# A change to a kernel

A Trainium2 kernel in raw Bass. Each change is traced through the code before it is run; then its result is given, and at the end why.

## The inputs

From the reference program:

~~~python
D_MODEL = 1024
BATCH = 1
SEQ = 512
DEPTH = 2
DEC_BATCH = 8
DEC_SEQ = 4
PAST_LEN = 2048
PAGE_SIZE = 128
SSM_GROUP = 16
N_GROUPS = D_MODEL // SSM_GROUP
SSM_STATE = 64
HEAD_DIM = 64
N_HEADS = D_MODEL // HEAD_DIM
N_KV_HEADS = 4
Q_PER_KV = N_HEADS // N_KV_HEADS
WINDOW = 128
NUM_BUCKETS = 32
MAX_DISTANCE = 128
D_FF = ((8 * D_MODEL // 3 + 127) // 128) * 128
CONV_WIDTH = 3
PLE_DIM = 256
N_A_LAYERS = DEPTH // 2
N_B_LAYERS = DEPTH - N_A_LAYERS
EPS = 1e-6
kernel_name = 'yoco_s5_swa_sink_convffn_step'
~~~

The reference program's inputs, by name, type and shape:

~~~text
x_prompt: float32 [1, 512, 1024]
x_sample: float32 [8, 4, 1024]
state_ssm_re: float32 [1, 8, 64, 64]
state_ssm_im: float32 [1, 8, 64, 64]
state_ffn_conv: float32 [2, 8, 2, 5632]
cache_k_win: float32 [8, 128, 4, 64]
cache_v_win: float32 [8, 128, 4, 64]
p_prompt: float32 [2, 1, 512, 256]
p_sample: float32 [2, 8, 4, 256]
g_mix: float32 [2, 1024]
g_ffn: float32 [2, 1024]
g_ple: float32 [2, 1024]
ssm_lam_re: float32 [1, 64, 64]
ssm_lam_im: float32 [1, 64, 64]
ssm_log_dt: float32 [1, 64]
ssm_b_re: float32 [1, 64, 64, 16]
ssm_b_im: float32 [1, 64, 64, 16]
ssm_c_re: float32 [1, 64, 16, 64]
ssm_c_im: float32 [1, 64, 16, 64]
ssm_d: float32 [1, 1024]
w_glu: float32 [1, 1024, 2048]
b_glu: float32 [1, 2048]
g_kv: float32 [1024]
w_k: float32 [1024, 256]
w_v: float32 [1024, 256]
k_norm: float32 [64]
w_q: float32 [1, 1024, 1024]
q_norm: float32 [1, 64]
sinks: float32 [1, 16]
w_o: float32 [1, 1024, 1024]
rel_bias: float32 [32, 16]
w_up: float32 [2, 1024, 5632]
conv_w: float32 [2, 3, 5632]
conv_b: float32 [2, 5632]
w_down: float32 [2, 2816, 1024]
w_ple_in: float32 [2, 256, 1024]
w_ple_gate: float32 [2, 1024, 1024]
~~~

## The kernel

This version passes the check below. Parts that the changes do not touch are left out, as marked.

~~~python
import math
from contextlib import ExitStack
import numpy as np
import concourse.bass as bass
from concourse import mybir
F32 = mybir.dt.float32
F32R = mybir.dt.float32r
I32 = mybir.dt.int32
ALU = mybir.AluOpType
ACT = mybir.ActivationFunctionType
AX_X = mybir.AxisListType.X
P = 128
D = 1024
KC = D // P
SEQ = 512
NSEQ = 8
STEPS = 4
NTOK = SEQ + NSEQ * STEPS
HT = NTOK // 2
HP = SEQ // 2
HS_ = HT - HP
NBLK = SEQ // STEPS
HB = HT // STEPS
HPB = HP // STEPS
NCOL = NTOK // STEPS
PAIRS = 32
FQ = 4
CG = 16
FF = 2816
FC = FF // P
EXT = 2 + SEQ + NSEQ * (2 + STEPS)
# ... lines 32 to 38 left out
NBUCK = 32
MAXD = 128
PLE = 256
SLOT = 11
EPS = 1e-6
NEG = -1.0e30
BW = 384
# ... lines 46 to 52 stand in the diff
    c[:, C_ID:C_ID + P] = np.eye(P, dtype=np.float32)
    for x in range(BW):
        d = BW - P - 1 - x
        if 0 <= d <= WIN:
            half = NBUCK // 2
            if d < half:
                b = d
# ... lines 60 to 69 left out
    for row in range(P):
        c[row, C_BM + 32 + row // STEPS % RQ] = 1.0
# ... lines 72 to 76 left out
        self.eng, self.sem, self.base, self.k, self.i, self.per = eng, sem, 0, 0, None, 0
    def link(self, ins):
        self.k += 1
        ins.then_inc(self.sem, 1)
        at = self.base + self.k
        self.eng.wait_ge(self.sem, at if self.i is None else self.i * self.per + at)
# ... lines 83 to 89 left out
def build(nc, x_prompt, x_sample, state_ssm_re, state_ssm_im, state_ffn_conv, cache_k_win, cache_v_win,
# ... lines 91 to 95 left out
    with ExitStack() as ctx:
# ... lines 97 to 114 left out
        def sem(name):
            name, _ = shared(name)
            if name not in sems:
                sems[name] = ctx.enter_context(nc.semaphore(name))
            return sems[name]
        def before(name):
            return shared(name)[1]
        base = (nc.sbuf_base + 31) // 32 * 32
        room = (nc.sbuf_usable_end - base) // 32 * 32
        ctx.enter_context(nc.sbuf_tensor("arena", [P, room // 4 - 8], F32))
# ... lines 125 to 133 left out
        H = perm("H", [P, KC, NTOK])
        n_at = perm.at
        NH = perm("NH", [P, KC, NTOK], F32R)
        nl_at = perm.at
        NL = perm("NL", [P, KC, NTOK], F32R)
        RAW = perm("RAW", [P, 2, SLOT, P])
        SPL = perm("SPL", [P, 2, 2, SLOT, P], F32R)
        WK = perm("WK", [P, 4, WKW])
        RSTD = perm("RSTD", [P, NTOK])
# ... lines 143 to 145 left out
        VEC = perm("VEC", [P, V_N])
# ... lines 147 to 150 left out
        TT = RSTD
        SQ = WK[:, 0, 0:NTOK]
        NT = [WK[:, 1, 0:NTOK], WK[:, 2, 0:NTOK]]
        SG = WK[:, 3, 0:NTOK]
        U = nc.alloc_sbuf_tensor_at("U", [P, KC, NTOK], F32, offset=n_at)
        PC = nc.alloc_sbuf_tensor_at("PC", [P, KC, NTOK], F32, offset=nl_at)
        ph1 = Region(perm.at)
        EROT = ph1("EROT", [P, 2, PAIRS, NBLK])
        CAC = ph1("CAC", [P, 5, 2, PAIRS, CG])
        H0 = ph1("H0", [P, 2, NSEQ, PAIRS])
        VSM = ph1("VSM", [P, 2, NSEQ, PAIRS])
        FS = ph1("FS", [P, 2, PAIRS])
# ... lines 163 to 175 stand in the diff
        T1 = WK[:, 2:4, :].rearrange("p a b -> p (a b)")[:, 0:2 * FQ * NBLK]
        YT, ZT = WK[:, 0, 0:NTOK], WK[:, 1, 0:NTOK]
        XS = nc.alloc_sbuf_tensor_at("XS", [P, 5, D], F32, offset=xs_at)
        stg = Region(max(xs_room, xs_at + 5 * D * 4))
        LAMS = stg("LAMS", [64, P])
        VECS = stg("VECS", [V_N, P])
        CPS = stg("CPS", [88, 4, P])
        CS_ = stg("CSTG", [P, 2, 4, P])
# ... lines 184 to 190 stand in the diff
        AH = ff("AH", [P, FC, NTOK], F32R)
        AL = ff("AL", [P, FC, NTOK], F32R)
        PTH = ff("PTH", [P, 2, NTOK], F32R)
        PTL = ff("PTL", [P, 2, NTOK], F32R)
        CSP = ff("CSP", [P, 2 * FC, 2 * NSEQ])
        CT = ff("CT", [P, 2 * FC, 18])
        fst = Region(perm.at)
# ... lines 198 to 202 left out
        FSO = nc.alloc_sbuf_tensor_at("FSO", [PAIRS, 2, P], F32, offset=xs_at)
# ... lines 204 to 206 left out
        QN = at("QN", [P, KC, NTOK])
        KN = at("KN", [P, 2, NTOK])
        VT = at("VT", [P, 2, NTOK])
# ... lines 210 to 232 left out
        ACC = ctx.enter_context(nc.psum_tensor("ACC", [P, 4, 512], F32))
        SS = ctx.enter_context(nc.psum_tensor("SS", [P, 2, 512], F32))
        MI = ctx.enter_context(nc.psum_tensor("MI", [P, 2, 512], F32))
# ... lines 236 to 250 left out
        def _(sp):
            LOAD = [sem("load0"), sem("load1")]
            with nc.allow_non_contiguous_dma(reason="64 small elements"):
                sp.dma_start(IDN[:], consts[:, C_ID:C_ID + P]).then_inc(sem("const_in"), 16)
                sp.dma_start(SEL[:], consts[0:2, C_SEL:C_SEL + P]).then_inc(sem("const_in"), 16)
                sp.dma_start(LAMS[0:32, :], ssm_lam_re[0].rearrange("(q a) s -> q (a s)", a=2)).then_inc(sem("lam_in"), 16)
                sp.dma_start(LAMS[32:64, :], ssm_lam_im[0].rearrange("(q a) s -> q (a s)", a=2)).then_inc(sem("lam_in"), 16)
                sp.dma_start(LD2[:], ssm_log_dt[0].rearrange("(q a) -> a q", a=2)).then_inc(sem("lam_in"), 16)
            for r, src in enumerate((ssm_b_re, ssm_b_im)):
                sp.dma_start(BC[:, r], src[0].rearrange("(q a) s c -> (a s) q c", a=2)).then_inc(sem("b_in"), 16)
            for r, src in enumerate((ssm_c_re, ssm_c_im)):
                for t in range(4):
                    for a in range(2):
                        sp.dma_start(CS_[:, r, t, 64 * a:64 * a + 64],
                                     src[0].rearrange("(t q a) c s -> t a q c s", t=4, a=2)[t, a]).then_inc(sem("c_in"), 16)
            for b in range(4):
                sp.dma_start(XS[:, b, :], x_prompt[0, P * b:P * b + P, :]).then_inc(sem("x_in"), 16)
            sp.dma_start(XS[0:32, 4, :], x_sample.rearrange("b t d -> (b t) d")).then_inc(sem("x_in"), 16)
            for at0, src in ((V_GMIX, g_mix), (V_GFFN, g_ffn), (V_GPLE, g_ple)):
                sp.dma_start(VECS[at0:at0 + 16, :], src.rearrange("l (c p) -> (l c) p", p=P)).then_inc(sem("vec_in"), 16)
            sp.dma_start(VECS[V_GKV:V_GKV + 8, :], g_kv.rearrange("(c p) -> c p", p=P)).then_inc(sem("vec_in"), 16)
            sp.dma_start(VECS[V_D:V_D + 8, :], ssm_d.rearrange("l (c p) -> (l c) p", p=P)).then_inc(sem("vec_in"), 16)
            sp.dma_start(VECS[V_BGLU:V_BGLU + 16, :], b_glu.rearrange("l (c p) -> (l c) p", p=P)).then_inc(sem("vec_in"), 16)
            for row, src in ((V_KN, k_norm.rearrange("(a d) -> a d", a=1)), (V_QN, q_norm)):
                for a in range(2):
                    sp.dma_start(VECS[row:row + 1, 64 * a:64 * a + 64], src).then_inc(sem("vec_in"), 16)
            for r, src in enumerate((state_ssm_re, state_ssm_im)):
                for hf in range(2):
                    sp.dma_start(STS[:, r, hf, :],
                                 src[0].rearrange("b (h q a) s -> h b q (a s)", h=2, a=2)[hf]).then_inc(sem("st_in"), 16)
            for l in range(2):
                sp.dma_start(CPS[0:44, 2 * l, :], conv_b[l].rearrange("(c p) -> c p", p=P)).then_inc(sem("cp_in"), 16)
                sp.dma_start(CPS[44:88, 2 * l, :], conv_w[l, 0].rearrange("(c p) -> c p", p=P)).then_inc(sem("cp_in"), 16)
                sp.dma_start(CPS[0:44, 2 * l + 1, :], conv_w[l, 1].rearrange("(c p) -> c p", p=P)).then_inc(sem("cp_in"), 16)
                sp.dma_start(CPS[44:88, 2 * l + 1, :], conv_w[l, 2].rearrange("(c p) -> c p", p=P)).then_inc(sem("cp_in"), 16)
            def columns(w, c0, n=P):
                return w.rearrange("(k p) n -> p k n", p=P)[:, :, bass.ds(c0, n)]
            def stream(name, parts):
                def turn(i, free):
                    for u in range(2):
                        if free:
                            sp.wait_ge(sem("split_done"), i * 2 + (strip_of(name, u) - 1))
                        todo = parts(i, u)
                        for dst, src in todo:
                            sp.dma_start(dst, src).then_inc(LOAD[u], 64 // len(todo))
# ... lines 296 to 301 stand in the diff
                    with sp.Fori(0, n) as i:
                        turn(i, True)
            def up_parts(l):
                return lambda i, u: [(RAW[:, u, 0:KC, :], columns(w_up[l], i * P + FF * u))]
            def down_parts(l):
                return lambda i, u: [(RAW[:, u, 0:SLOT, :],
                                      w_down[l, SLOT * P * u:SLOT * P * (u + 1), :].rearrange("(k p) n -> p k n", p=P)[:, :, bass.ds(i * P, P)])]
# ... lines 309 to 315 left out
            for s in range(4):
                sp.wait_ge(sem("split_done"), strip_of("kv", s) - 1)
                sp.dma_start(RAW[:, s % 2, 0:KC, :], columns((w_k, w_v)[s // 2], (s % 2) * P)).then_inc(LOAD[s % 2], 64)
            for s in range(8):
                p2, r = s // 4, s % 4
                sp.wait_ge(sem("split_done"), strip_of("q", s) - 1)
                for a in range(2):
                    sp.dma_start(RAW[:, s % 2, 0:KC, HD * a:HD * a + HD],
# ... lines 324 to 332 left out
        def _(pool):
            chain = Chain(pool, sem("pool_chain"))
            LOAD = [sem("load0"), sem("load1")]
            PIN = nc.gpsimd
            chain.link(PIN.memset(ONES[:], 1.0))
            chain.link(PIN.memset(EPSB[:], EPS))
            chain.link(PIN.memset(BONES[0:64, 64:128], 0.0))
            chain.link(PIN.memset(BONES[64:128, 0:64], 0.0))
            chain.link(PIN.memset(BONES[0:64, 0:64], 1.0))
            chain.link(PIN.memset(BONES[64:128, 64:128], 1.0))
            PIN.memset(TIC[:], 0.0).then_inc(sem("ones_set"), 1)
            pool.wait_ge(sem("a_ready"), 1)
            pool.wait_ge(sem("c_turned"), 2)
            def wide(j):
                return PR[:, j, :].unsqueeze(2).to_broadcast([P, PAIRS, CG])
            tab = [TAB[:, j, :].rearrange("p (q c) -> p q c", c=CG) for j in range(2)]
            for i in range(4):
                for o in range(2):
                    chain.link(PIN.tensor_tensor(tab[0], CAC[:, i, 0], wide(A_RE + o), ALU.mult))
                    chain.link(PIN.tensor_tensor(tab[1], CAC[:, i, 1], wide(A_IM - o), ALU.mult))
                    chain.link(PIN.tensor_tensor(CAC[:, i + 1, o], tab[0], tab[1], (ALU.subtract, ALU.add)[o]))
            PIN.memset(TAB[:, 0, 0:1], 0.0).then_inc(sem("ca_ready"), 1)
            pool.wait_ge(sem("x_turned"), KC + 1)
# ... lines 356 to 361 stand in the diff
                pool.wait_ge(LOAD[u], (n - u) * 32 + 64)
                if count:
                    pool.wait_ge(sem("strip_done"), n - 1)
                PIN.tensor_tensor(TIC[:], EPSB[:], EPSB[:], ALU.add)
                PIN.tensor_scalar(hi, RAW[:, u, 0:kt, :], 1.0, 1.0, ALU.mult, ALU.mult).then_inc(sem("high_done"), 1)
                pool.wait_ge(sem("high_done"), n + 1)
                PIN.tensor_tensor(lo, RAW[:, u, 0:kt, :], hi.bitcast(F32), ALU.subtract).then_inc(sem("split_done"), 1)
# ... lines 369 to 377 left out
        def _(pe):
            mm = nc.tensor.matmul
            tr = nc.tensor.transpose
            def turn(out, in_, rows):
                return tr(out, in_, IDN[0:rows, 0:rows])
            pe.wait_ge(sem("const_in"), 32)
            pe.wait_ge(sem("lam_in"), 48)
            turn(SS[:, 0, 0:64], LAMS[:], 64)
            mm(SS[:, 0, 64:96], SEL[:], LD2[:], start=True, stop=True).then_inc(sem("lam_turned"), 1)
# ... lines 387 to 392 left out
            for m in range(KC):
                if m >= 2:
                    pe.wait_ge(sem("x_turned"), m - 1)
                for b in range(4):
                    last = turn(MI[:, m % 2, P * b:P * b + P], XS[:, b, P * m:P * m + P], P)
                last.then_inc(sem("x_made"), 1)
            for m in range(KC):
                last = turn(ACC[:, 0, 32 * m:32 * m + 32], XS[0:32, 4, P * m:P * m + P], 32)
            last.then_inc(sem("x_made"), 1)
            pe.wait_ge(sem("vec_in"), 160)
            turn(SS[:, 1, 0:V_N], VECS[:], V_N).then_inc(sem("vec_made"), 1)
            pe.wait_ge(sem("cp_in"), 128)
            for t in range(4):
                last = turn(ACC[:, 1, 88 * t:88 * t + 88], CPS[:, t, :], 88)
# ... lines 407 to 409 left out
            for r in range(2):
                for h in range(2):
                    last = turn(MI[:, r, P * h:P * h + P], STS[:, r, h, :], P)
            last.then_inc(sem("st_made"), 1)
            def sumsq(name, m, start=False, stop=False):
                pe.wait_ge(sem(name + "_sq"), m + 1 + before(name + "_sq"))
                for h in range(2):
                    last = mm(SS[:, h, 0:HT], ONES[:], SQ[:, HT * h:HT * h + HT], start=start, stop=stop)
                last.then_inc(sem(name + "_summed"), 1)
            pe.wait_ge(sem("ones_set"), 1)
            pe.wait_ge(sem("lam_taken"), 1)
            pe.wait_ge(sem("vec_done"), 1)
# ... lines 422 to 468 stand in the diff
                            rows = slice(32 * q, 32 * q + 32)
# ... lines 470 to 495 stand in the diff
                for h in range(2):
                    last = turn(MI[:, 0, P * (2 * r + h):P * (2 * r + h) + P],
                                VSM[:, r, 4 * h:4 * h + 4, :].rearrange("p b q -> p (b q)"), P)
            last.then_inc(sem("fs_turned"), 1)
            def product(u, out, kt, k0, xh, xl, start, stop, w0=0, ready=None):
                for k in range(kt):
                    if ready:
                        pe.wait_ge(sem(ready), k0 + k + 1 + before(ready))
                    for n, (w, x) in enumerate(((0, xh), (0, xl), (1, xh))):
                        for h in range(2):
                            last = mm(out[:, h, :], SPL[:, u, w, w0 + k, :], x[:, k0 + k, HT * h:HT * h + HT],
# ... lines 507 to 516 left out
            pe.wait_ge(sem("v_taken"), KC)
            glu(0, ready="z_split", free=False)
            glu(1)
            pe.wait_ge(sem("y_taken"), KC)
# ... lines 521 to 613 left out
            mm(MI[0:16, 0, 0:BW], RB[:], OHB[:], start=True, stop=True).then_inc(sem("rb_made"), 1)
# ... lines 615 to 769 left out
            for b in range(5):
                if b >= 2:
                    pe.wait_ge(sem("y_done"), b - 1)
                for m in range(KC):
                    if b < 4:
                        src = H[:, m, HT * (b // 2) + P * (b % 2):HT * (b // 2) + P * (b % 2) + P]
# ... lines 776 to 780 left out
        def _(act):
            chain = Chain(act, sem("act_chain"))
            A = nc.scalar.activation
            def copy(out, in_, **kw):
                return A(out, in_, ACT.Copy, **kw)
            def store(dst, src):
                act.dma_start(dst, src).then_inc(sem("out"), 16)
                outs[0] += 16
            def square(name, m, src, first=False, count=None):
# ... lines 790 to 792 left out
                A(SQ, src, ACT.Square).then_inc(sem(name + "_sq"), 1)
            def root(name):
                act.wait_ge(sem(name + "_summed"), KC + before(name + "_summed"))
                A(halves(RSTD[:]), SS[:, :, 0:HT], ACT.Sqrt, bias=EPSB[:], scale=1.0 / D).then_inc(sem(name + "_root"), 1)
            def high(name, dst):
                with act.Fori(0, KC // 2) as i:
                    for u in range(2):
                        act.wait_ge(sem(name + "_nt"), i * 2 + (u + 1) + before(name + "_nt"))
                        copy(dst[:, i * 2 + u, :], NT[u]).then_inc(sem(name + "_high"), 1)
            for r in range(2):
                act.wait_ge(sem("c_made"), r + 1)
                copy(CAC[:, 0, r].rearrange("p q c -> p (q c)"), ACC[:, 2 + r, :]).then_inc(sem("c_turned"), 1)
            for m in range(KC):
                act.wait_ge(sem("x_made"), m + 1)
                copy(halves(H[:, m, :])[:, :, 0:HP], MI[:, m % 2, :].rearrange("p (h t) -> p h t", h=2)).then_inc(sem("x_turned"), 1)
            act.wait_ge(sem("x_made"), KC + 1)
            copy(H[:].rearrange("p m (h t) -> p m h t", h=2)[:, :, :, HP:HT],
                 ACC[:, 0, 0:256].rearrange("p (m h t) -> p m h t", m=KC, h=2)).then_inc(sem("x_turned"), 1)
            act.wait_ge(sem("x_turned"), KC + 1)
            act.wait_ge(sem("vec_made"), 1)
            copy(VEC[:], SS[:, 1, 0:V_N]).then_inc(sem("vec_done"), 1)
            act.wait_ge(sem("cp_made"), 1)
            copy(CP[:].rearrange("p l v c -> p (l v c)"), ACC[:, 1, 0:352]).then_inc(sem("vec_done"), 1)
            act.wait_ge(sem("st_made"), 1)
            for r in range(2):
                copy(H0[:, r].rearrange("p b (h q) -> p h b q", h=2),
                     MI[:, r, 0:256].rearrange("p (h b q) -> p h b q", h=2, b=NSEQ)).then_inc(sem("h0_done"), 1)
            for m in range(KC):
                if m:
                    act.wait_ge(sem("n0_summed"), m + before("n0_summed"))
                A(SQ, H[:, m, :], ACT.Square).then_inc(sem("n0_sq"), 1)
# ... lines 824 to 831 stand in the diff
                for r in range(2):
                    d = dst[:, :, r, :].rearrange("p i (q a c) -> p i a q c", q=FQ, a=2)
                    s_ = CAC[:, i0:i0 + n, r, FQ * f:FQ * f + FQ, :]
# ... lines 835 to 842 stand in the diff
            expand_b(0)
# ... lines 844 to 852 stand in the diff
                    act.wait_ge(sem("z_split"), f)
                A(ZT, YT, ACT.Gelu_apprx_tanh).then_inc(sem("gelu_done"), 1)
                act.wait_ge(sem("gelu_done"), f + 1)
                copy(NH[:, f, :], ZT).then_inc(sem("z_high"), 1)
            for f in range(KC):
# ... lines 858 to 891 stand in the diff
                    gelu(f - 1)
            gelu(KC - 1)
            act.wait_ge(sem("fs_turned"), 1)
            copy(FSO[:].rearrange("q r n -> q (r n)"), MI[0:PAIRS, 1, 0:256])
            copy(VSO[:].rearrange("p r h n -> p (r h n)"), MI[:, 0, :]).then_inc(sem("fs_out"), 1)
            act.wait_ge(sem("fs_out"), 1)
            for r, (dp, ds_) in enumerate(((ssm_re_p, ssm_re_s), (ssm_im_p, ssm_im_s))):
# ... lines 899 to 908 left out
            def gate(i):
                act.wait_ge(sem("strip_done"), i * 2 + 2)
                act.wait_ge(sem("glu_taken0"), i)
                A(halves(SG), acc(1), ACT.Sigmoid, bias=VEC[:, bass.ds(i + (V_BGLU + KC), 1)]).then_inc(sem("glu_taken1"), 1)
            act.wait_ge(sem("strip_done"), 2)
            act.wait_ge(sem("z_split"), KC)
            A(halves(SG), acc(1), ACT.Sigmoid, bias=VEC[:, V_BGLU + KC:V_BGLU + KC + 1]).then_inc(sem("glu_taken1"), 1)
            gate(1)
            square("n1", 0, H[:, 0, :], True)
# ... lines 918 to 921 left out
            def up(l):
# ... lines 923 to 930 left out
                copy(PTH[:].rearrange("p c (h t) -> p c h t", h=2)[:, :, :, HP:HT],
                     ACC[:, 3, 0:64].rearrange("p (c h t) -> p c h t", c=2, h=2)).then_inc(sem("p_high%d" % l), 1)
                root(norm)
                high(norm, NH)
                def body(i, start=False):
                    for u, what in enumerate(("_gate", "_val")):
# ... lines 937 to 941 left out
                        copy(E[:, 2 + SEQ:EXT].rearrange("p (h b s) -> p h b s", h=2, s=6)[:, :, :, 2:6],
                             acc(u)[:, :, HP:HT].rearrange("p h (b t) -> p h b t", t=STEPS)).then_inc(sem(name + what), 1)
# ... lines 944 to 992 left out
            with nc.allow_non_contiguous_dma(reason="a few small vectors"):
                act.dma_start(SNK[:], sinks.to_broadcast([P, 16])).then_inc(sem("snk_in"), 16)
# ... lines 995 to 999 left out
            act.dma_start(bias_rows, RBR[:].unsqueeze(1).to_broadcast([16, P, BW])).then_inc(sem("rows_out"), 16)
# ... lines 1001 to 1008 left out
            for b in range(NSEQ):
                for k in range(KVH):
                    act.dma_start(SBT[16 * b:16 * b + 16, k, :], window(RQ * k, RQ * k + RQ, STEPS, WIN + STEPS)).then_inc(sem("sbt_in"), 16)
            high("xq", XQH)
            def head_square(n):
                src = KN[:, n, :] if n < 2 else QN[:, n - 2, :]
                if n:
                    act.wait_ge(sem("head_summed"), n)
                A(SQ, src, ACT.Square).then_inc(sem("head_sq"), 1)
            def head_root(n):
# ... lines 1019 to 1021 left out
                A(halves(SG), SS[:, :, 0:HT], ACT.Sqrt, bias=EPSB[:], scale=1.0 / HD).then_inc(sem("head_root"), 1)
# ... lines 1023 to 1072 left out
            def take_out(g):
# ... lines 1074 to 1077 left out
                copy(NH[rows, 4 * (kv // 2):4 * (kv // 2) + 4, tok:tok + P],
                     SS[rows, g % 2, :].rearrange("p (r t) -> p r t", r=4)).then_inc(sem("att_high"), 1)
# ... lines 1080 to 1112 left out
            for b in range(5):
# ... lines 1114 to 1117 left out
                copy(YS[0:rows, b % 2, :].rearrange("p (a n) -> p a n", a=2),
                     ACC[0:rows, 2 * (b % 2):2 * (b % 2) + 2, :]).then_inc(sem("y_done"), 1)
                act.wait_ge(sem("y_done"), b + 1)
                dst = y_prompt[0, P * b:P * b + P, :] if b < 4 else y_sample.rearrange("b t d -> (b t) d")
                act.dma_start(dst, YS[0:rows, b % 2, :]).then_inc(sem("y_out%d" % (b % 2)), 16)
# ... lines 1123 to 1125 left out
        def _(dve):
            chain = Chain(dve, sem("dve_chain"))
# ... lines 1128 to 1130 left out
            cp = nc.vector.tensor_copy
            def STT(out, in0, scalar, in1, op0, op1):
                return nc.vector.scalar_tensor_tensor(out=out, in0=in0, scalar=scalar, in1=in1, op0=op0, op1=op1)
            M_, A_, S_ = ALU.mult, ALU.add, ALU.subtract
            def pr(j):
                return PR[:, j, :]
# ... lines 1137 to 1139 left out
            cp(pr(X0), SS[:, 0, 64:96]).then_inc(sem("lam_taken"), 1)
# ... lines 1141 to 1154 left out
            def times(o_re, o_im, a_re, a_im, b_re, b_im):
                link(T(pr(X4), a_re, b_re, M_))
                link(T(pr(X5), a_im, b_im, M_))
                link(T(pr(X6), a_re, b_im, M_))
                link(T(pr(X7), a_im, b_re, M_))
                link(T(o_re, pr(X4), pr(X5), S_))
                link(T(o_im, pr(X6), pr(X7), A_))
# ... lines 1162 to 1180 left out
            link(T(pr(X5), pr(X5), pr(X1), A_))
            link(STT(pr(X6), pr(X5), -1.0, pr(X5), M_, ALU.max))
            link(TS(pr(X7), pr(X6), -1.0, 1.0, M_, A_))
            link(TS(pr(X6), pr(X6), -1.0, 2.0, M_, A_))
            link(T(pr(X6), pr(X6), pr(X5), M_))
            link(T(pr(X5), pr(X4), pr(X7), M_))
            link(T(pr(X8), pr(X3), pr(X6), M_))
            link(T(pr(C1), pr(X5), pr(X8), S_))
            link(T(pr(X5), pr(X3), pr(X7), M_))
            link(T(pr(X8), pr(X4), pr(X6), M_))
            link(T(pr(S1), pr(X5), pr(X8), A_))
            link(T(pr(A_RE), pr(MAG), pr(C1), M_))
            T(pr(A_IM), pr(MAG), pr(S1), M_).then_inc(sem("a_ready"), 1)
            dve.wait_ge(sem("a_ready"), 1)
            link(T(pr(X0), pr(LR), pr(LR), M_))
            link(T(pr(X1), pr(LI), pr(LI), M_))
            link(T(pr(X0), pr(X0), pr(X1), A_))
            link(nc.vector.reciprocal(pr(X0), pr(X0)))
            link(TS(pr(X1), pr(A_RE), 1.0, None, S_))
            link(T(pr(X2), pr(X1), pr(LR), M_))
            link(T(pr(X3), pr(A_IM), pr(LI), M_))
            link(T(pr(X2), pr(X2), pr(X3), A_))
            link(T(pr(F_RE), pr(X2), pr(X0), M_))
            link(T(pr(X2), pr(A_IM), pr(LR), M_))
            link(T(pr(X3), pr(X1), pr(LI), M_))
            link(T(pr(X2), pr(X2), pr(X3), S_))
            link(T(pr(F_IM), pr(X2), pr(X0), M_))
            times(pr(A2_RE), pr(A2_IM), pr(A_RE), pr(A_IM), pr(A_RE), pr(A_IM))
# ... lines 1209 to 1220 stand in the diff
                return x.rearrange("p (f q c) -> p f q c", f=KC, q=FQ)
            bc = [BC[:, r].rearrange("p (f q) c -> p f q c", q=FQ) for r in range(2)]
            te = [four(TE[:, j, 0:512]) for j in range(2)]
            for k in range(4):
                src = bc if k == 0 else [pc(k - 1, 0), pc(k - 1, 1)]
                re, im = (F_RE, F_IM) if k == 0 else (A_RE, A_IM)
                for o in range(2):
                    link(T(te[0], src[0], wide((re, im)[o]), M_))
                    link(T(te[1], src[1], wide((im, re)[o]), M_))
                    last = T(pc(k, o), te[0], te[1], (S_, A_)[o])
                    if k == 3 and o == 1:
# ... lines 1232 to 1261 stand in the diff
                last = nc.vector.memset(HSV[:, par, :, :, 0:1], 0.0)
                link(last)
            nc.vector.memset(TIC2[:], 0.0).then_inc(sem("e_ready"), 1)
# ... lines 1265 to 1292 stand in the diff
                    for q in range(FQ):
                        last = nc.vector.tensor_tensor_scan(
                            t1[:, r, NBLK * q:NBLK * q + NBLK], PR[:, R4, FQ * f + q:FQ * f + q + 1].to_broadcast([P, NBLK]),
                            v[:, r, NBLK * q:NBLK * q + NBLK], 0.0, M_, A_)
                link(last)
                link(T(v, t1, e[0], M_))
                link(T(t2, t1, e[1], M_))
                if f >= 2:
                    dve.wait_ge(sem("y_made"), f - 1)
                for r in range(2):
                    a = V[:, r]
                    b = T2[:, 1 - r]
                    op = (S_, A_)[r]
                    T(HSV[:, par, r, :, 1:HPB], a[:, :, 0:HPB - 1], b[:, :, 0:HPB - 1], op)
                    T(HSV[:, par, r, :, HB:HB + HPB], a[:, :, HPB - 1:NBLK - 1], b[:, :, HPB - 1:NBLK - 1], op)
# ... lines 1308 to 1319 stand in the diff
            for f in range(KC):
                scan(f)
                if f:
                    skip(f - 1)
            a4 = [pr(j).unsqueeze(1).to_broadcast([P, NSEQ, PAIRS]) for j in (A4_RE, A4_IM)]
            tv = [V[:, j].rearrange("p q c -> p (q c)")[:, 0:NSEQ * PAIRS].rearrange("p (b q) -> p b q", b=NSEQ) for j in range(2)]
            for r in range(2):
                link(T(tv[0], H0[:, 0], a4[r], M_))
                link(T(tv[1], H0[:, 1], a4[1 - r], M_))
                link(T(tv[0], tv[0], tv[1], (S_, A_)[r]))
# ... lines 1330 to 1335 left out
            with dve.Fori(0, KC) as i:
                dve.wait_ge(sem("strip_done"), i * 2 + 2)
                dve.wait_ge(sem("glu_taken1"), i + 1)
                STT(halves(NT[0]), acc(0), VEC[:, bass.ds(i + V_BGLU, 1)], halves(SG), A_, M_).then_inc(sem("glu_taken0"), 1)
                dve.wait_ge(sem("glu_taken0"), i + 1)
                T(H[:, i, :], H[:, i, :], NT[0], A_).then_inc(sem("n1_h"), 1)
                dve.wait_ge(sem("n1_h"), i + 1 + before("n1_h"))
            def normalize(name, g0, lo, hi, done):
                def chunk(m, u, later=True):
                    if later:
                        dve.wait_ge(sem(done), m - 1 + before(done))
                    STT(NT[u], H[:, m, :], VEC[:, bass.ds(m + g0, 1)] if later else VEC[:, g0 + m:g0 + m + 1], RSTD[:],
                        M_, M_).then_inc(sem(name + "_nt"), 1)
                def rest(m, u):
                    dve.wait_ge(sem(name + "_high"), m + 1 + before(name + "_high"))
                    T(lo[:, m, :], NT[u], hi[:, m, :].bitcast(F32), S_).then_inc(sem(done), 1)
# ... lines 1352 to 1360 left out
            def up(l):
# ... lines 1362 to 1375 left out
                def body(i, start=False):
                    for u, what in enumerate(("_gate", "_val")):
# ... lines 1378 to 1388 left out
                        STT(C, E[:, 0:CONV], col(1), C, M_, A_).then_inc(sem(name + ("_cg", "_cv")[u]), 1)
# ... lines 1390 to 1395 left out
                    T(halves(TT[:])[:, :, HP:HT].rearrange("p h (b t) -> p h b t", t=STEPS), smp(2), smp(3), M_).then_inc(sem(name + "_prod"), 1)
                    dve.wait_ge(sem(name + "_high"), i + 1 + before(name + "_high"))
                    T(AL[:, i, :], TT[:], AH[:, i, :].bitcast(F32), S_).then_inc(sem(name + "_low"), 1)
# ... lines 1399 to 1403 left out
            def add_chunks(stage, norm, per):
                with dve.Fori(0, KC // 2) as i:
                    for u in range(2):
                        dve.wait_ge(sem("strip_done"), i * (2 * per) + (first[stage] + per * (u + 1)))
                        T(halves(H[:, i * 2 + u, :]), acc(u), halves(H[:, i * 2 + u, :]), A_).then_inc(sem(norm + "_h"), 1)
            def ple(l):
# ... lines 1410 to 1413 left out
                with dve.Fori(0, KC) as i:
# ... lines 1415 to 1417 left out
                    T(H[:, i, :], H[:, i, :], NT[0], A_).then_inc(sem(nxt + "_h"), 1)
# ... lines 1419 to 1429 left out
            for n in range(10):
# ... lines 1431 to 1433 left out
                if n < 2:
                    STT(row, row, VEC[:, g:g + 1], SG, M_, M_).then_inc(sem("head_done"), 1)
                else:
                    STT(row, row, VEC[:, g:g + 1], SG, M_, M_).then_inc(sem("head_done"), 1)
# ... lines 1438 to 1470 left out
            def rest(g):
# ... lines 1472 to 1475 left out
                T(NL[rows, 4 * (kv // 2):4 * (kv // 2) + 4, tok:tok + P], SS[rows, g % 2, :].rearrange("p (r t) -> p r t", r=4),
                  NH[rows, 4 * (kv // 2):4 * (kv // 2) + 4, tok:tok + P].bitcast(F32), S_).then_inc(sem("att_taken"), 1)
# ... lines 1478 to 1489 left out
            for kv in range(KVH):
                rows = slice(HD * (kv % 2), HD * (kv % 2) + HD)
                for h in range(2):
                    dst = (slice(4 * (kv // 2), 4 * (kv // 2) + 4), slice(HT * h + HP, HT * h + HT))
# ... lines 1494 to 1502 left out
            cp(HSMP[:].rearrange("p m (h t) -> p m h t", h=2),
               H[:].rearrange("p m (h t) -> p m h t", h=2)[:, :, :, HP:HT]).then_inc(sem("hsmp"), 1)
# ... lines 1505 to 1526 left out
~~~

## The check

Each version is built for the chip and then run in the instruction-level simulator with its race detector on. The run must end, and the outputs must be finite and agree with the reference within bounds. A version can fail by a data race, a semaphore race, a deadlock, NaN or inf, wrong values, a read of memory that it has not written, or a refusal by the build. The simulator fills memory that was never written with NaN and refuses most reads of bytes that still belong to an earlier tile. The race detector takes semaphore waits and drains, with what follows from them, as order. Queue order serves between TensorE's matmuls and transposes, except in the row-tile case below; on another engine it does not order a compute instruction's write after an earlier compute instruction's read, whatever the distance. It also counts as data races, when nothing orders them, two engines on one PSUM bank and 32-partition quadrant, reads included; two matmuls from different row tiles of one tiling mode into one bank and quadrant; and two Pool instructions in which different Q7 cores both read or both write the same 16 partitions, the cores being counted from each operand's start partition. A wait on an engine's compute instruction covers its earlier compute instructions. Most reads of SBUF or PSUM bytes last written under another tensor's name are refused, padding included.

## Change 1, to the kernel above

~~~diff
--- before.py
+++ after.py
@@ -46,7 +46,8 @@
 C_ID, C_OH, C_BM, C_SEL, C_W = 0, 128, 128 + BW, 164 + BW, 292 + BW
 (LR, LI, DT, A_RE, A_IM, C1, S1, R4, E_RE, E_IM, MAG, X0, X1, X2, X3, X4, X5, X6, X7, X8, F_RE, F_IM,
  A2_RE, A2_IM, A4_RE, A4_IM, KI) = range(27)
-PRN_ = 27
+TURNS = 27
+PRN_ = TURNS + 3 * 7
 V_GMIX, V_GFFN, V_GPLE, V_GKV, V_D, V_BGLU, V_KN, V_QN, V_N = 0, 16, 32, 48, 56, 64, 80, 81, 82
 def constants():
     c = np.zeros((P, C_W), np.float32)
@@ -163,13 +164,14 @@
         PRN = PRN_
         PR = ph1("PR", [P, PRN, PAIRS])
         xs_at = ph1.at
-        BT = ph1("BT", [P, 8, 2, P])
-        PBD = ph1("PBD", [P, 8, P])
+        BT = ph1("BT", [P, FQ, 2, P])
+        PBD = ph1("PBD", [P, FQ, 2, 4, 32])
         CBD = ph1("CBD", [P, 4, 2, P])
         C0BD = ph1("C0BD", [P, 2, P])
         KM = ph1("KM", [P, 2, 4, P])
+        TB = ph1("TB", [P, 2, 2, 8, NBLK // 2])
         xs_room = ph1.at
-        UF = ph1("UF", [P, 2, NTOK])
+        UZ = ph1("UZ", [P, 2, FQ, NCOL])
         V = ph1("V", [P, 2, FQ, NBLK])
         T2 = ph1("T2", [P, 2, FQ, NBLK])
         HSV = ph1("HSV", [P, 2, 2, FQ, NCOL])
@@ -184,7 +186,7 @@
         STS = stg("STS", [P, 2, 2, P])
         BC = stg("BC", [P, 2, PAIRS, CG])
         TAB = stg("TAB", [P, 2, 512])
-        TE = stg("TE", [P, 2, 1024])
+        TE = stg("TE", [P, 2, 512])
         LD2 = stg("LD2", [2, PAIRS])
         SEL = stg("SEL", [2, P])
         ff = Region(perm.at)
@@ -296,6 +298,15 @@
                 n = dict(order)[name] // 2
                 if name == "glu":
                     turn(0, False)
+                    sp.wait_ge(sem("e_ready"), 1)
+                    for f in range(KC):
+                        sp.wait_ge(sem("u_ready"), f + 1)
+                        if f >= 2:
+                            sp.wait_ge(sem("v_made"), f - 1)
+                        for j in range(STEPS):
+                            for q in range(FQ):
+                                sp.dma_start(UZ[32 * j:32 * j + 32, f % 2, q, :],
+                                             U[32 * q:32 * q + 32, f, NCOL * j:NCOL * j + NCOL]).then_inc(sem("uz_in%d" % (f % 2)), 16)
                     with sp.Fori(1, n) as i:
                         turn(i, True)
                 else:
@@ -356,6 +367,24 @@
             for t in (BT, PBD, CBD, C0BD):
                 chain.link(PIN.memset(t[:], 0.0))
             PIN.memset(KM[:], 0.0).then_inc(sem("zeros_set"), 1)
+            pool.wait_ge(sem("turns_in"), 1)
+            PIN.memset(EROT[:, 0, :, 0:1], 1.0)
+            chain.link(PIN.memset(EROT[:, 1, :, 0:1], 0.0))
+            for g in range(PAIRS // 8):
+                pairs = slice(8 * g, 8 * g + 8)
+                for lv in range(7):
+                    m = 2 ** lv
+                    for r in range(2):
+                        by = PR[:, TURNS + 3 * lv + r:TURNS + 3 * lv + r + 2, pairs].unsqueeze(3).to_broadcast([P, 2, 8, m])
+                        last = PIN.tensor_tensor(TB[:, r, :, :, 0:m],
+                                                 EROT[:, r, pairs, 0:m].unsqueeze(1).to_broadcast([P, 2, 8, m]), by, ALU.mult)
+                    chain.link(last)
+                    PIN.tensor_tensor(EROT[:, 0, pairs, m:2 * m], TB[:, 0, 0, :, 0:m], TB[:, 1, 0, :, 0:m], ALU.subtract)
+                    last = PIN.tensor_tensor(EROT[:, 1, pairs, m:2 * m], TB[:, 0, 1, :, 0:m], TB[:, 1, 1, :, 0:m], ALU.add)
+                    if lv < 6:
+                        chain.link(last)
+                last.then_inc(sem("turns_ready"), 1)
+                pool.wait_ge(sem("turns_ready"), g + 1)
             def split(name, i, u, kt, count):
                 n = i * 2 + strip_of(name, u)
                 hi, lo = SPL[:, u, 0, 0:kt, :], SPL[:, u, 1, 0:kt, :]
@@ -422,47 +451,49 @@
             for m in range(KC):
                 sumsq("n0", m, m == 0, m == KC - 1)
             Y = SS[:].rearrange("p a (i n) -> p (a i) n", i=2)
-            def prep(f, par, early=False):
+            KAT = 2 * NCOL
+            def prep(f):
                 pe.wait_ge(sem("pbd_ready"), f + 1)
-                if not early:
-                    pe.wait_ge(sem("bt_a"), f)
-                    pe.wait_ge(sem("bt_d"), f)
-                for j in range(8):
-                    last = turn(MI[:, j // 4, P * (j % 4):P * (j % 4) + P], PBD[:, j, :], P)
+                if f:
+                    pe.wait_ge(sem("bt_done"), f)
+                for q in range(FQ):
+                    for r in range(2):
+                        last = turn(MI[:, q // 2, P * (2 * (q % 2) + r):P * (2 * (q % 2) + r) + P],
+                                    PBD[:, q, r].rearrange("p j c -> p (j c)"), P)
                 last.then_inc(sem("p_turned"), 1)
-            def kernels(f, wait_y=True):
-                if wait_y:
-                    pe.wait_ge(sem("y_taken"), f - 1)
+            def inputs(f):
+                pe.wait_ge(sem("c0_ready"), f + 1)
+                if f:
+                    pe.wait_ge(sem("v_taken"), f)
+                    pe.wait_ge(sem("k_done"), f)
+                    pe.wait_ge(sem("vsm_done"), f)
                 for q in range(FQ):
                     rows = slice(32 * q, 32 * q + 32)
                     for t in range(4):
                         for r in range(2):
-                            last = mm(SS[rows, 0, 32 * t:32 * t + 32], PBD[:, 2 * t + r, rows], C0BD[:, r, rows],
+                            last = mm(ACC[rows, 0, KAT + 32 * t:KAT + 32 * t + 32], PBD[:, q, r, 3 - t, :], C0BD[:, r, rows],
                                       start=r == 0, stop=r == 1, skip_group_check=True)
                 last.then_inc(sem("k_made"), 1)
-            def inputs(f, par, early=False):
-                pe.wait_ge(sem("bt_a"), f + 1)
-                pe.wait_ge(sem("bt_d"), f + 1)
-                pe.wait_ge(sem("uf_ready"), f + 1)
-                if not early:
-                    pe.wait_ge(sem("v_taken"), f)
+                pe.wait_ge(sem("bt_done"), f + 1)
+                pe.wait_ge(sem("uz_in%d" % (f % 2)), 16 * FQ * STEPS * (f // 2 + 1))
                 for q in range(FQ):
-                    rows = slice(64 * (q // 2), 64 * (q // 2) + 64)
                     for r in range(2):
-                        for j in range(STEPS):
-                            last = mm(ACC[:, q, NCOL * r:NCOL * r + NCOL], BT[rows, 2 * (3 - j) + r, q % 2, :],
-                                      UF[rows, par, j:NTOK:STEPS], start=j == 0, stop=j == 3, skip_group_check=True)
+                        last = mm(ACC[:, q, NCOL * r:NCOL * r + NCOL], BT[:, q, r, :], UZ[:, f % 2, q, :],
+                                  start=True, stop=True, skip_group_check=True)
                 last.then_inc(sem("v_made"), 1)
-            def outputs(f, par, early=False):
+            def outputs(f):
+                par = f % 2
                 pe.wait_ge(sem("k_done"), f + 1)
                 pe.wait_ge(sem("cbd_ready"), f + 1)
                 pe.wait_ge(sem("h_ready"), f + 1)
                 pe.wait_ge(sem("h0_placed"), f + 1)
-                if not early:
+                if f:
                     pe.wait_ge(sem("y_taken"), f)
+                else:
+                    pe.wait_ge(sem("n0_root"), 1 + before("n0_root"))
                 for i in range(STEPS):
                     for j in range(i + 1):
-                        mm(Y[:, i, 0:NCOL], KM[:, par, i - j, :], UF[:, par, j:NTOK:STEPS], start=j == 0, stop=False,
+                        mm(Y[:, i, 0:NCOL], KM[:, par, i - j, :], U[:, f, NCOL * j:NCOL * j + NCOL], start=j == 0, stop=False,
                            skip_group_check=True)
                     for r in range(2):
                         for q in range(FQ):
@@ -470,26 +501,12 @@
                             last = mm(Y[rows, i, 0:NCOL], CBD[:, i, r, rows], HSV[:, par, r, q, :], start=False,
                                       stop=r == 1, skip_group_check=True)
                 last.then_inc(sem("y_made"), 1)
-            prep(0, 0, True)
-            pe.wait_ge(sem("n0_root"), 1 + before("n0_root"))
-            pe.wait_ge(sem("c0_ready"), 1)
-            kernels(0, False)
-            inputs(0, 0, True)
-            prep(1, 1)
-            pe.wait_ge(sem("c0_ready"), 2)
-            pe.wait_ge(sem("k_done"), 1)
-            kernels(1, False)
-            inputs(1, 1)
-            pe.wait_ge(sem("k_done"), 2)
-            outputs(0, 0, True)
-            for f in range(2, KC):
-                prep(f, f % 2)
-                pe.wait_ge(sem("c0_ready"), f + 1)
-                kernels(f)
-                inputs(f, f % 2)
-                pe.wait_ge(sem("k_done"), f + 1)
-                outputs(f - 1, (f - 1) % 2)
-            outputs(KC - 1, 1)
+            for f in range(KC):
+                prep(f)
+                inputs(f)
+                if f:
+                    outputs(f - 1)
+            outputs(KC - 1)
             pe.wait_ge(sem("fs_ready"), 1)
             for r in range(2):
                 turn(MI[0:PAIRS, 1, P * r:P * r + P], FS[:, r, :], P)
@@ -824,8 +841,8 @@
             act.wait_ge(sem("ones_set"), 1)
             root("n0")
             def expand_b(f):
-                src = PC[:, f, 0:512].rearrange("p (j q c) -> p j q c", j=8, q=FQ)
-                dst = PBD[:].rearrange("p j (q a c) -> p j a q c", q=FQ, a=2)
+                src = PC[:, f, 0:512].rearrange("p (x c) -> p x c", c=CG)
+                dst = PBD[:].rearrange("p q r j (a c) -> p (q r j) a c", a=2)
                 copy(dst[0:64, :, 0], src[0:64])
                 copy(dst[64:128, :, 1], src[64:128]).then_inc(sem("pbd_ready"), 1)
             def expand_c(f, i0, n, dst, name):
@@ -835,8 +852,6 @@
                     copy(d[0:64, :, 0], s_[0:64], scale=1.0 - 2.0 * r)
                     last = copy(d[64:128, :, 1], s_[64:128], scale=1.0 - 2.0 * r)
                 last.then_inc(sem(name), 1)
-            def place_u(f):
-                copy(UF[:, f % 2, :], U[:, f, :]).then_inc(sem("uf_ready"), 1)
             C0V = C0BD[:].rearrange("p (i r) c -> p i r c", i=1)
             act.wait_ge(sem("zeros_set"), 1)
             act.wait_ge(sem("pc_ready"), 1)
@@ -844,9 +859,7 @@
             act.wait_ge(sem("ca_ready"), 1)
             expand_c(0, 0, 1, C0V, "c0_ready")
             expand_c(0, 1, 4, CBD[:], "cbd_ready")
-            act.wait_ge(sem("u_ready"), KC)
             act.wait_ge(sem("e_ready"), 1)
-            place_u(0)
             def gelu(f):
                 act.wait_ge(sem("y_taken"), f + 1)
                 if f:
@@ -858,34 +871,32 @@
                 act.wait_ge(sem("p_turned"), f + 1)
                 if f:
                     act.wait_ge(sem("v_made"), f)
-                for q in range(2):
+                for h in range(2):
+                    last = copy(BT[:, 2 * h:2 * h + 2].rearrange("p q r s -> p (q r s)"), MI[:, h, :])
+                last.then_inc(sem("bt_done"), 1)
+                act.wait_ge(sem("k_made"), f + 1)
+                if f + 1 < KC:
+                    expand_b(f + 1)
+                    expand_c(f + 1, 0, 1, C0V, "c0_ready")
+                act.wait_ge(sem("v_made"), f + 1)
+                if f >= 2:
+                    act.wait_ge(sem("y_made"), f - 1)
+                for q in range(FQ):
                     rows = slice(32 * q, 32 * q + 32)
-                    last = copy(BT[rows, :, q % 2, :], MI[rows].rearrange("p a (j s) -> p (a j) s", j=4))
-                last.then_inc(sem("bt_a"), 1)
-                act.wait_ge(sem("v_made"), f + 1)
-                if f:
-                    act.wait_ge(sem("h_ready"), f)
+                    last = copy(KM[rows, f % 2, :, rows],
+                                ACC[rows, 0, 2 * NCOL:2 * NCOL + P].rearrange("p (t c) -> p t c", t=4))
+                last.then_inc(sem("k_done"), 1)
                 for r in range(2):
                     src = ACC[:, :, NCOL * r:NCOL * r + NCOL].rearrange("p q (h c) -> p q h c", h=2)
-                    copy(V[:, r].rearrange("p q (h c) -> p q h c", h=2), src[:, :, :, 0:HPB])
                     for h in range(2):
                         last = copy(VSM[:, r, 4 * h:4 * h + 4, FQ * f:FQ * f + FQ].rearrange("p b q -> p q b"),
                                     src[:, :, h, HPB:HB])
-                last.then_inc(sem("v_taken"), 1)
-                if f >= 2:
-                    act.wait_ge(sem("y_made"), f - 1)
+                last.then_inc(sem("vsm_done"), 1)
                 for r in range(2):
                     for h in range(2):
                         last = copy(HSV[:, f % 2, r].rearrange("p q (h c) -> p q h c", h=2)[:, :, h, HPB:HB],
                                     H0[:, r, 4 * h:4 * h + 4, FQ * f:FQ * f + FQ].rearrange("p b q -> p q b"))
                 last.then_inc(sem("h0_placed"), 1)
-                if f + 1 < KC:
-                    act.wait_ge(sem("k_made"), f + 1)
-                    expand_b(f + 1)
-                    expand_c(f + 1, 0, 1, C0V, "c0_ready")
-                    if f:
-                        act.wait_ge(sem("y_made"), f)
-                    place_u(f + 1)
                 if f:
                     act.wait_ge(sem("y_made"), f)
                     expand_c(f, 1, 4, CBD[:], "cbd_ready")
@@ -1209,12 +1220,9 @@
             times(pr(A4_RE), pr(A4_IM), pr(A2_RE), pr(A2_IM), pr(A2_RE), pr(A2_IM))
             link(T(pr(R4), pr(MAG), pr(MAG), M_))
             link(T(pr(R4), pr(R4), pr(R4), M_))
-            times(pr(E_RE), pr(E_IM), pr(C1), pr(S1), pr(C1), pr(S1))
-            times(pr(E_RE), pr(E_IM), pr(E_RE), pr(E_IM), pr(E_RE), pr(E_IM))
             dve.wait_ge(sem("b_in"), 32)
             def pc(k, r):
-                o = (2 * k + r) * FQ * CG
-                return PC[:, :, o:o + FQ * CG].rearrange("p f (q c) -> p f q c", c=CG)
+                return PC[:, :, 0:FQ * 8 * CG].rearrange("p f (q x c) -> p f q x c", q=FQ, x=8)[:, :, :, 4 * r + 3 - k, :]
             def wide(j):
                 return pr(j).rearrange("p (f q) -> p f q", q=FQ).unsqueeze(3).to_broadcast([P, KC, FQ, CG])
             def four(x):
@@ -1232,30 +1240,27 @@
                         last.then_inc(sem("pc_ready"), 1)
                     else:
                         link(last)
+            tw = [pr(TURNS + j) for j in range(2)]
+            times(tw[0], tw[1], pr(C1), pr(S1), pr(C1), pr(S1))
+            times(tw[0], tw[1], tw[0], tw[1], tw[0], tw[1])
+            link(cp(pr(TURNS + 2), tw[0]))
+            for lv in range(1, 7):
+                t = TURNS + 3 * lv
+                T(PR[:, X4:X4 + 2, :], PR[:, t - 3:t - 1, :], PR[:, t - 3:t - 1, :], M_)
+                link(T(pr(X6), pr(t - 3), pr(t - 2), M_))
+                T(pr(t), pr(X4), pr(X5), S_)
+                T(pr(t + 2), pr(X4), pr(X5), S_)
+                link(T(pr(t + 1), pr(X6), pr(X6), A_))
+            cp(pr(X0), pr(X4)).then_inc(sem("turns_in"), 1)
             def reciprocal_root(name):
                 dve.wait_ge(sem(name + "_root"), 1 + before(name + "_root"))
                 link(nc.vector.reciprocal(RSTD[:], RSTD[:]))
             dve.wait_ge(sem("vec_done"), 2)
             reciprocal_root("n0")
             for m in range(KC):
-                STT(U[:, m, :], H[:, m, :], VEC[:, V_GMIX + m:V_GMIX + m + 1], RSTD[:], M_, M_).then_inc(sem("u_ready"), 1)
-            link(nc.vector.memset(EROT[:, 0, :, 0:1], 1.0))
-            link(nc.vector.memset(EROT[:, 1, :, 0:1], 0.0))
-            m = 1
-            while m < NBLK:
-                npair = min(PAIRS, 1024 // m)
-                for q0 in range(0, PAIRS, npair):
-                    def sl(r, a):
-                        return EROT[:, r, q0:q0 + npair, a:a + m]
-                    def tw(j):
-                        return PR[:, j, q0:q0 + npair].unsqueeze(2).to_broadcast([P, npair, m])
-                    t = [TE[:, j, 0:npair * m].rearrange("p (q c) -> p q c", c=m) for j in range(2)]
-                    for o in range(2):
-                        link(T(t[0], sl(0, 0), tw((E_RE, E_IM)[o]), M_))
-                        link(T(t[1], sl(1, 0), tw((E_IM, E_RE)[o]), M_))
-                        link(T(sl(o, m), t[0], t[1], (S_, A_)[o]))
-                times(pr(E_RE), pr(E_IM), pr(E_RE), pr(E_IM), pr(E_RE), pr(E_IM))
-                m *= 2
+                STT(U[:, m, :].rearrange("p (i c) -> p c i", i=STEPS), H[:, m, :].rearrange("p (c i) -> p c i", i=STEPS),
+                    VEC[:, V_GMIX + m:V_GMIX + m + 1], RSTD[:].rearrange("p (c i) -> p c i", i=STEPS),
+                    M_, M_).then_inc(sem("u_ready"), 1)
             dve.wait_ge(sem("h0_done"), 2)
             dve.wait_ge(sem("ca_ready"), 1)
             for par in range(2):
@@ -1265,28 +1270,21 @@
             dve.wait_ge(sem("e_ready"), 1)
             def scan(f):
                 par = f % 2
-                dve.wait_ge(sem("p_turned"), f + 1)
-                if f:
-                    dve.wait_ge(sem("v_made"), f)
-                for q in range(2, 4):
-                    rows = slice(32 * q, 32 * q + 32)
-                    last = cp(BT[rows, :, q % 2, :], MI[rows].rearrange("p a (j s) -> p (a j) s", j=4))
-                last.then_inc(sem("bt_d"), 1)
-                dve.wait_ge(sem("k_made"), f + 1)
-                if f >= 2:
-                    dve.wait_ge(sem("y_made"), f - 1)
-                for q in range(FQ):
-                    rows = slice(32 * q, 32 * q + 32)
-                    last = cp(KM[rows, par, :, rows], SS[rows, 0, 0:P].rearrange("p (t c) -> p t c", t=4))
-                last.then_inc(sem("k_done"), 1)
-                dve.wait_ge(sem("v_taken"), f + 1)
                 t1 = T1.rearrange("p (r q c) -> p r (q c)", r=2, q=FQ)
                 t2 = T2[:].rearrange("p r q c -> p r (q c)")
                 v = V[:].rearrange("p r q c -> p r (q c)")
                 e = [EROT[:, r, FQ * f:FQ * f + FQ, :].rearrange("p q c -> p (q c)").unsqueeze(1).to_broadcast([P, 2, FQ * NBLK])
                      for r in range(2)]
-                link(T(t1, v, e[0], M_))
-                link(T(t2, v, e[1], M_))
+                dve.wait_ge(sem("v_made"), f + 1)
+                if f % 2 == 0:
+                    dve.wait_ge(sem("turns_ready"), f // 2 + 1)
+                for j, dst in enumerate((T1.rearrange("p (r x) -> p r x", r=2), t2)):
+                    for r in range(2):
+                        last = T(dst[:, r].rearrange("p (q h c) -> p q h c", q=FQ, h=2),
+                                 ACC[:, :, NCOL * r:NCOL * r + NCOL].rearrange("p q (h c) -> p q h c", h=2)[:, :, :, 0:HPB],
+                                 EROT[:, j, FQ * f:FQ * f + FQ, :].rearrange("p q (h c) -> p q h c", h=2), M_)
+                last.then_inc(sem("v_taken"), 1)
+                dve.wait_ge(sem("v_taken"), f + 1)
                 link(T(v[:, 0], t1[:, 0], t2[:, 1], A_))
                 link(T(v[:, 1], t1[:, 1], t2[:, 0], S_))
                 for r in range(2):
@@ -1308,12 +1306,12 @@
                     last = T(FS[:, r, FQ * f:FQ * f + FQ], a[:, :, NBLK - 1], b[:, :, NBLK - 1], op)
                 last.then_inc(sem("h_ready"), 1)
                 dve.wait_ge(sem("h_ready"), f + 1)
-            YV = SS[:].rearrange("p a (i n) -> p (a i) n", i=2)[:, :, 0:NCOL].rearrange("p i c -> p c i")
+            YV = SS[:].rearrange("p a (i n) -> p (a i) n", i=2)[:, :, 0:NCOL]
             def skip(f):
                 dve.wait_ge(sem("y_made"), f + 1)
                 if f:
                     dve.wait_ge(sem("gelu_done"), f)
-                STT(YT.rearrange("p (c i) -> p c i", i=STEPS), U[:, f, :].rearrange("p (c i) -> p c i", i=STEPS),
+                STT(YT.rearrange("p (c i) -> p i c", i=STEPS), U[:, f, :].rearrange("p (i c) -> p i c", i=STEPS),
                     VEC[:, V_D + f:V_D + f + 1], YV, M_, A_).then_inc(sem("y_taken"), 1)
                 dve.wait_ge(sem("z_high"), f + 1)
                 T(NL[:, f, :], ZT, NH[:, f, :].bitcast(F32), S_).then_inc(sem("z_split"), 1)
~~~

### Trace

1. Hunks in order.
- Constants: `PR` grows to 48 rows, `TURNS` = 27, 3 rows per level.
- ph1: `BT` [P,4,2,128], `PBD` [P,4,2,4,32], new `TB`, `UF` replaced by `UZ` [P,2,4,136].
- stg: `TE` halved.
- SP: SBUF-to-SBUF DMAs from `U` to `UZ`; waits `e_ready`, `u_ready`, `v_made`; increments `uz_in0/1`.
- Pool: builds `EROT` through `TB`; `turns_in`, `turns_ready`.
- PE: kernels move from `SS` bank 0 to `ACC` bank 0, columns 272..399; input matmuls use `BT`, `UZ`; outputs read `U`; new loop.
- ACT: `expand_b` layout, `place_u` removed, all of `BT` copied, `KM` copy moved here, `V` copy removed; `bt_done`, `k_done`, `vsm_done`.
- DVE: `pc` layout, `TURNS` rows, `U` written step-major, `EROT` loop removed, scan reads `ACC` directly, `skip` relaid.

2. Space and overlay. In floats per partition: `PR` +672, `BT` 2048 to 1024, `PBD` unchanged at 1024, `TB` +2048, `UZ` 1088 as `UF` was, `TE` -1024. The total cannot be formed from the printed lines. The region from `xs_at` is 1024+1024+1024+256+1024+2048 = 6400 floats, above the 5120 of `XS`, so `xs_room` is the stg base. `TB` spans floats 4352..6399 and overlaps the end of `XS`. Pool writes `TB` only after `pool.wait_ge(sem("x_turned"), KC + 1)`, which follows all transposes of `XS`. `TB` is written before each read, so that overlay is ordered.

3. `UZ` lies over the stg tensors. Are they still in use when SP writes it? `UZ` covers 4352 bytes: `LAMS` 512, `VECS` 512, `CPS` 2048 and part of `CSTG`. SP first waits `e_ready`. DVE raises it after `vec_done` 2, `h0_done` 2 and `ca_ready`, and `ca_ready` follows `c_turned` 2. Those waits cover the PE readers of all four tensors.

4. The DMAs. Each slot takes 16 DMAs of 16, so 256 per trip, and PE waits `16 * FQ * STEPS * (f // 2 + 1)`: 256 for f=0,1, 1024 for f=6,7. Can trip f+2 fill the count early? SP issues it after `v_made >= f + 1`, which PE raises after its own wait on that slot. That same wait protects the slot rewrite. Destination [32,136] and source [32,136] agree, and all 128 partitions of the slot get written.

5. The `EROT` build on Pool. `by` takes rows t+r and t+r+1: (re, im) for r=0 and (im, re) for r=1, since row t+2 copies re. The results are e0·re − e1·im and e0·im + e1·re, which is correct. Each level links after the second `TB` write and after the second `EROT` write. At lv=6, m=64, the `turns_ready` wait replaces the link before `TB` is rewritten. All operands start at partition 0, so each core stays on its own 16 partitions. DVE waits `turns_ready >= f // 2 + 1`; pairs 4f..4f+3 lie in group f//2, and the odd f is covered by the even one before it.

6. The DVE `TURNS` rows. X4 and X5 get re² and im², X6 gets re·im, and a link follows. The three readers end in a link before X4 is rewritten. `cp(pr(X0), pr(X4))` follows a link. Pool reads rows 27 and up only after `turns_in`.

7. Layouts. `pc(k, r)` puts power k at x = 4r+3−k, so `PBD[:, q, r, j]` holds power 3−j. The transpose puts (j, a, c) on rows, matching `UZ` row 32j, step j with power 3−j. The kernel matmul uses `PBD[:, q, r, 3 - t, :]`, which is power t. The transpose goes to bank q//2 at offset 2(q%2)+r, which matches the `BT` copy order (q r s). Each group in bank 0 closes before the next `start`, and that clears bits, not data. Values look consistent.

8. `PBD`, `C0BD`, `BT` and `MI`. ACT rewrites `PBD` and `C0BD` after `k_made >= f + 1`, which follows both the transposes and the kernel matmuls. `BT` is rewritten after `v_made >= f`. `MI` is rewritten after `bt_done >= f`. These pairs are closed.

9. PE against readers of `ACC`. `inputs(f)` waits `v_taken`, `k_done` and `vsm_done` at f before writing bank 0. ACT reads `ACC` only after `act.wait_ge(sem("v_made"), f + 1)`, and DVE does the same. PE's next `ACC` write is in `inputs(f+1)`, behind those three waits. The PE side holds.

10. ACT against DVE on `ACC`. In trip f, ACT runs:
- `act.wait_ge(sem("v_made"), f + 1)`, and for f>=2 `y_made >= f - 1`;
- `copy(KM[rows, f % 2, :, rows], ACC[rows, 0, 2 * NCOL:2 * NCOL + P]...)` over all four quadrants of bank 0;
- the `VSM` copies from `ACC[:, :, NCOL * r:NCOL * r + NCOL]`, banks 0..3, all 128 partitions.

DVE in `scan(f)` runs:
- `dve.wait_ge(sem("v_made"), f + 1)` and `turns_ready`;
- four `T(...)` reading `ACC[:, :, NCOL * r:NCOL * r + NCOL]...[:, :, :, 0:HPB]`, banks 0..3, all partitions.

Does anything order the two? For f=0, DVE's waits are `e_ready`, `v_made >= 1` and `turns_ready >= 1`. `v_made` 1 follows ACT's `bt_done` 1, which ACT raises before its `ACC` reads. `turns_ready` comes from Pool, which depends on `turns_in` and `x_turned`, both earlier. DVE never waits on `k_done` or `vsm_done`. In the other direction, ACT no longer waits on `v_taken` or `h_ready`. It now raises neither, and its `h_ready` wait went with the `V` copy. Before the change only ACT read `ACC` here. The Trainium skill's page "PSUM — Partial Sum Buffer" states that a ScalarE read with a VectorE read on one bank and quadrant collides even at disjoint columns, and the check counts that as a race. Both readers are unordered on every trip, starting at f=0.

11. Deadlock before that point? For f=0, PE needs `pbd_ready` 1, `c0_ready` 1, `bt_done` 1 and `uz_in0` 256. ACT supplies the first three without waiting on PE beyond `p_turned`. SP needs `e_ready` and `u_ready`, both from DVE before its scan. Pool's `turns_in` comes before its `split` loop, and SP's `glu` turn 0 does not wait on `split_done`. No cycle forms. For later trips, `outputs(f-1)` needs `cbd_ready` f, which ACT raises after `y_made >= f - 1` in trip f−1, and PE has issued that already.

12. Remaining places. `KM` is rewritten after `y_made >= f - 1`. `V` sits over `CSTG` and `STS`, and `T2` over `STS` and `BC`; DVE writes them after `e_ready` and after its own linked reads of `BC`. `SS` is written by outputs after `n0_root` or `y_taken`. `skip` writes `NL[:, f]` over `PC[:, f]` after `z_high`, when `expand_b(f)` is long done. `te` needs 512 columns and has them. Each DVE op takes one PSUM input. The DMA reads of `U[:, f]` precede ACT's `NH[:, f]` write through `uz_in`, `y_made` and `y_taken`.

13. Forecast. No operand in the printed lines breaks a build rule, and no cycle appears. The first fault met is the unordered ACT and DVE reads of `ACC` banks 0..3 after `v_made` 1. It lacks an ordering wait on every schedule, so the run should fail as a PSUM bank conflict, a data race.

Verdict before the run: it fails with a data race (chance of passing: 3 in 100).

### Result

The version failed with a data race.

~~~text
PsumBankConflict: PSUM bank conflict (core 0): DVE READ(ACC) and the earlier Activation READ(ACC) both use PSUM bank 0, partitions 0-31, and nothing orders them: the earlier instruction is Activation instruction #50 and engine DVE is only synchronized with Activation instructions through #36.
Prior Instruction I-6345 : ACT Activation out=[dt.float32@VSM_69_set+384:[[512, 128], [1, 4], [32, 4]]] in=[dt.float32@ACC_set+268:[[2048, 128], [512, 4], [1, 4]], 0, 1, 0] func=ActivationFunctionType.Copy  update:S[vsm_done]++1
Current Instruction I-7885 : DVE TensorTensor wait:S[turns_ready]>=1 out=[dt.float32@WK_54_set+1132:[[2264, 128], [1, 512]]] in=[dt.float32@ACC_set:[[2048, 128], [512, 4], [68, 2], [1, 64]], dt.float32@EROT_66_set:[[8192, 128], [1, 512]]] op=AluOpType.mult 
~~~

## Trying a fix

Step 10 found it. Activation #50, the `VSM` copy at `ACC` offset 268, raises `vsm_done`; the DVE product is synchronized only through Activation #36. The repair must order both readers. A DVE wait on `vsm_done` covers the `KM` and `VSM` copies together.

~~~diff
--- before.py
+++ after.py
@@ -1279,4 +1279,5 @@
                 if f % 2 == 0:
                     dve.wait_ge(sem("turns_ready"), f // 2 + 1)
+                dve.wait_ge(sem("vsm_done"), f + 1)
                 for j, dst in enumerate((T1.rearrange("p (r x) -> p r x", r=2), t2)):
                     for r in range(2):
~~~

DVE's `ACC` reads now follow ACT's in the same trip, and ACT's next ones follow `v_made`, which PE raises after `v_taken`. The new risk is a cycle, but ACT reaches `vsm_done` f + 1 needing only `y_made` f - 1 and the gelu of f - 2, whose `skip` precedes `scan(f)`. Counts match at one per trip. A fault hidden so far, in the `UZ` DMAs, overlays or unprinted lines, is the remaining doubt. Chance of passing: 82 in 100.

The patched version passed the check.

The run confirms that the wait closes the race in the check; the patched version was not run on a chip. It cures the fault, giving up the overlap of DVE's rotation reads with ACT's copies. An ACT wait for `v_taken` before the `KM` copies would order them too. The forecast's "needing only" is false: `vsm_done` f + 1 also needs `p_turned`, `k_made` and `v_made` at f + 1.

## Why change 1 failed

The check counts two engines on one PSUM bank and 32-partition quadrant as a race, reads included, so disjoint columns do not help. In the passing kernel only ACT read `ACC` in this loop; DVE read `V` after `v_taken`.

A chip would meet the fault when the reads overlap in time (not run): the Trainium skill's page "PSUM — Partial Sum Buffer" reports that such a pair raises `PSUM_COLLISION` and mostly returns wrong data.

The trace in hindsight. A slip in step 10 leaves its finding standing: of `v_taken` and `h_ready`, ACT had waited only on `h_ready` before the change, and `v_taken` it had raised. Step 10 decided the case by listing the waits of both readers. Step 11 is false where it says that ACT supplies the first three without waiting on PE beyond `p_turned`: before `expand_b(0)` ACT also waits on PE, among others for `n0_summed` in `root("n0")`. PE raises those before `prep(0)`, so no cycle follows. Step 11 rested partly on left-out lines: the `split` loop. The pass of the patched version settles, for the check, the space total left open in step 2, the layouts of step 7 and the absence of a cycle.

To carry over. When a change moves a PSUM read to another engine, list every ScalarE and VectorE access to those banks and quadrants, and look for waits that order the two engines' accesses, directly or through another engine. Two waits on the same PE semaphore order each engine after PE, not the two engines against each other. Disjoint columns of one bank and quadrant do not separate them.
